# A change to a kernel

A Trainium2 kernel in raw Bass. Each change is traced through the code before it is run; then its result is given, and at the end why.

## The inputs

From the reference program:

~~~python
D_MODEL = 1024
BATCH = 1
SEQ = 1024
DEPTH = 1
GRID_W = 64
CTX_LEN = 256
HEAD_DIM = 64
N_Q_HEADS = 12
N_KV_HEADS = 4
Q_PER_KV = N_Q_HEADS // N_KV_HEADS
ATTN_WIDTH = N_Q_HEADS * HEAD_DIM
KV_WIDTH = N_KV_HEADS * HEAD_DIM
N_FOURIER_GROUPS = 4
FOURIER_GROUP_DIM = 64
FOURIER_WIDTH = N_FOURIER_GROUPS * FOURIER_GROUP_DIM
MIX_WIDTH = FOURIER_WIDTH + ATTN_WIDTH
IN_WIDTH = FOURIER_WIDTH + ATTN_WIDTH + 2 * KV_WIDTH
Q_BLOCK = 128
ROPE_BASE = 10000.0
N_EXPERTS = 16
EC_CAPACITY_FACTOR = 2
D_EXPERT = 2048
N_MOD = 6
NORM_EPS = 1e-6
kernel_name = "hymba_fnet_gqa_ec_moe_dit"
_drawn_inputs = setup_inputs
def setup_inputs(seed: int = 0) -> dict:
    key = jax.random.key(seed)
    ks = jax.random.split(key, 20)
    f32 = jnp.float32
    nrm = lambda k, shp, s: jax.random.normal(k, shp, f32) * s
    return {
        "x": nrm(ks[0], (BATCH, SEQ, D_MODEL), 1.0),
        "c": nrm(ks[1], (BATCH, D_MODEL), 1.0),
        "ctx": nrm(ks[2], (BATCH, CTX_LEN, D_MODEL), 1.0),
        "c_ctx": nrm(ks[3], (D_MODEL,), 1.0),
        "w_mod": nrm(ks[4], (DEPTH, D_MODEL, N_MOD * D_MODEL), 0.5 * D_MODEL ** -0.5),
        "b_mod": nrm(ks[5], (DEPTH, N_MOD * D_MODEL), 0.02),
        "norm_mix_g": 1.0 + nrm(ks[6], (DEPTH, D_MODEL), 0.1),
        "norm_ffn_g": 1.0 + nrm(ks[7], (DEPTH, D_MODEL), 0.1),
        "w_in": nrm(ks[8], (DEPTH, D_MODEL, IN_WIDTH), D_MODEL ** -0.5),
        "w_four": nrm(ks[9], (DEPTH, N_FOURIER_GROUPS, FOURIER_GROUP_DIM, FOURIER_GROUP_DIM), FOURIER_GROUP_DIM ** -0.5),
        "q_norm_g": 1.0 + nrm(ks[10], (DEPTH, HEAD_DIM), 0.1),
        "k_norm_g": 1.0 + nrm(ks[11], (DEPTH, HEAD_DIM), 0.1),
        "w_out": nrm(ks[12], (DEPTH, MIX_WIDTH, D_MODEL), MIX_WIDTH ** -0.5),
        "w_router": nrm(ks[13], (DEPTH, D_MODEL, N_EXPERTS), D_MODEL ** -0.5),
        "w_gate": nrm(ks[14], (DEPTH, N_EXPERTS, D_MODEL, D_EXPERT), D_MODEL ** -0.5),
        "w_up": nrm(ks[15], (DEPTH, N_EXPERTS, D_MODEL, D_EXPERT), D_MODEL ** -0.5),
        "w_down": nrm(ks[16], (DEPTH, N_EXPERTS, D_EXPERT, D_MODEL), D_EXPERT ** -0.5),
        "final_norm_g": 1.0 + nrm(ks[17], (D_MODEL,), 0.1),
    }
def setup_inputs(seed=0):
    import zlib
    import numpy as np
    out = dict(_drawn_inputs(seed))
    spreads = {}
    factors = {'ctx': 8.0,
     'c_ctx': 3.504,
     'b_mod': 4.156,
     'norm_mix_g': 4.409,
     'norm_ffn_g': 3.05,
     'q_norm_g': 8.0,
     'k_norm_g': 8.0}
    for name, (base, spread) in spreads.items():
        noise = np.random.default_rng([zlib.crc32(name.encode()), seed]).standard_normal(out[name].shape)
        drawn = base * np.exp(spread * noise) if base else spread * noise
        out[name] = __import__('jax').numpy.asarray(drawn.astype(out[name].dtype))
    for name, factor in factors.items():
        out[name] = (out[name] * factor).astype(out[name].dtype)
    return out
~~~

## The kernel

This version passes the check below. Parts that the changes do not touch are left out, as marked.

~~~python
from contextlib import ExitStack
import numpy as np
import concourse.bass as bass
from concourse import mybir
P = 128
D = 1024
N = 1024
L = 256
HD = 64
NQ, NKV = 12, 4
REP = NQ // NKV
FG, FD = 4, 64
FW = FG * FD
QW, KW = NQ * HD, NKV * HD
IN = FW + QW + 2 * KW
QK = QW + KW
# ... lines 17 to 23 left out
KD = D // P
TL, TC = N // P, L // P
TS = TL + TC
KEYS = N + L
HALF = N // 2 + 1
UC = 512
UM = 256
# ... lines 31 to 39 left out
def constants():
    n, m = np.arange(N)[:, None], np.arange(HALF)[None, :]
    turn = 2 * np.pi * ((n * m) % N) / N
# ... lines 43 to 45 left out
    two = np.eye(P // FD)
# ... lines 47 to 54 left out
    rope = np.stack([cos, sin]).astype(np.float32)
    return {"dft": dft, "chan": chan, "rope": rope}
def build(nc, a, out):
    ctx = ExitStack()
    def dram(name, shape, dt):
        return nc.dram_tensor(name, shape, dt, kind="Internal").ap()
    def sem(name):
        return ctx.enter_context(nc.semaphore(name))
    def sb(name, shape, dt=F32, where=ctx):
        return where.enter_context(nc.sbuf_tensor(name, shape, dt))
    x_d = a["x"].rearrange("b (t p) d -> (b t) p d", p=P)
    ctx_d = a["ctx"].rearrange("b (t p) d -> (b t) p d", p=P)
    out_d = out.rearrange("b (t p) d -> (b t) p d", p=P)
    w_mod = a["w_mod"][0].rearrange("(k p) n -> p k n", p=P)
    w_in = a["w_in"][0].rearrange("(k p) n -> p k n", p=P)
# ... lines 70 to 72 left out
    def row(v):
        return v.partition_broadcast(P)
    q_d = dram("q_scratch", [TL, P, NQ * 2 * P], F32)
    h2_d = dram("h2_scratch", [N, D], F32)
    acc_d = dram("acc_scratch", [N, D], F32)
    with ctx:
        psum = ctx.enter_context(nc.psum_tensor("banks", [P, 8, 512], F32))
        ident = sb("ident", [P, P])
        ones = sb("ones", [P, P])
        rows = sb("rows", [P, 4, D])
        G1, SH2, SC2, G2 = range(4)
        aff = sb("aff", [E, N])
        eps_c = sb("eps_c", [P, 2])
        K = ExitStack()
        ks = sb("ks", [P, NKV, KEYS], F32R, K)
        vs = sb("vs", [P, TS, NKV, 2, HD], F32R, K)
        f_tok = sb("f_tok", [P, TL, FW], F32, K)
        y_t = sb("y_t", [P, 2, N], F32, K)
        A = ExitStack()
        unit = [sb(f"unit{i}", [P, KD, UM], F32, A) for i in range(2)]
        win = sb("win", [P, KD, IN], F32, A)
        vec = sb("vec", [5 * KD, P], F32, A)
        c_sig = sb("c_sig", [P, KD, 2], F32, A)
        bg_col = sb("bg_col", [P, 3 * KD], F32, A)
        bm_col, g_col = bg_col[:, 0:2 * KD], bg_col[:, 2 * KD:3 * KD]
        mod_col = sb("mod_col", [P, 2, 2, KD], F32, A)
        xt = sb("xt", [P, D], F32, A)
        xn = sb("xn", [P, D], F32, A)
        junk = sb("junk", [P, D], mybir.dt.bfloat16, A)
        ht = [sb(f"ht{i}", [P, KD, P], F32, A) for i in range(2)]
        stat = sb("stat", [P, 4], F32, A)
        prj = sb("prj", [P, IN], F32, A)
        g_qk = sb("g_qk", [P, 2, HD], F32, A)
        rope = sb("rope", [P, 2, TL, HD], F32, A)
        sq = sb("sq", [P, QK], F32, A)
# ... lines 108 to 150 stand in the diff
            def _(sp):
                for r, v in ((0, a["c"].rearrange("b (k p) -> (b k) p", p=P)), (KD, a["c_ctx"].rearrange("(k p) -> k p", p=P)),
# ... lines 153 to 191 stand in the diff
                pool.memset(ones[:, :], 1.0)
                pool.memset(eps_c[:, 0:1], -0.5)
                pool.memset(eps_c[:, 1:2], EPS * D)
                pool.wait_ge(s["pool_order"], 1)
                pool.affine_select(out=ident[:, :], in_=ident[:, :], compare_op=ALU.not_equal, fill=1.0,
                                   base=0, pattern=[[-1, P]], channel_multiplier=1).then_inc(s["ident_done"], 1)
# ... lines 198 to 210 stand in the diff
                    after(pool, s["hl_done"], n)
                    pool.tensor_tensor(sq[:, c0:QK], prj[:, FW + c0:FW + QK], prj[:, FW + c0:FW + QK], ALU.mult).then_inc(s["pool_qk"], 1)
                    pool.tensor_copy(vs[:, n, :, 0, :], prj[:, FW + QK:IN].rearrange("p (h d) -> p h d", d=HD)).then_inc(s["pool_v"], 1)
                    if kind == "lat":
                        pool.tensor_copy(f_tok[:, n - TC, :], prj[:, 0:FW]).then_inc(s["f_done"], 1)
                    pool.wait_ge(s["ss16_done"], n + 1)
                    after(pool, s["hl_done"], n)
# ... lines 218 to 233 stand in the diff
                        act.wait_ge(s["cols_done"], 2)
                    j = 1 if kind == "ctx" else 0
                    for k in range(KD // 2):
                        i = act.activation(ht[par][:, k, :], psum[:, XT, k * P:(k + 1) * P], ACT.Identity,
                                           scale=mod_col[:, 0, j, k:k + 1], bias=mod_col[:, 1, j, k:k + 1])
                    i.then_inc(s["hTa"], 1)
                def two(n, par, kind):
                    act.wait_ge(s["proj_done"], n + 1)
                    c0 = 0 if kind == "lat" else FW + QW
                    after(act, s["pool_v"], n)
                    after(act, s["v_done"], n)
                    if not isinstance(n, int) or n > TC:
                        act.wait_ge(s["f_done"], n - TC)
                    pj = psum[:, PJ:PJ + 3, :].rearrange("p a n -> p (a n)")
                    act.activation(prj[:, c0:IN], pj[:, c0:IN], ACT.Copy).then_inc(s["prj_done"], 1)
                def three(n, par, kind):
# ... lines 250 to 267 stand in the diff
                def link(ins):
                    order[0] += 1
                    ins.then_inc(s["dve_order"], 1)
# ... lines 271 to 277 stand in the diff
                    link(dve.tensor_tensor(mod_col[:, 0, j, :], cols[:, 1, j, :], bg_col[:, KD:2 * KD], ALU.add))
                    i = dve.scalar_tensor_tensor(out=mod_col[:, 0, j, :], in0=mod_col[:, 0, j, :], scalar=1.0,
# ... lines 280 to 292 stand in the diff
                    for k in range(KD // 2, KD):
# ... lines 294 to 300 stand in the diff
                    if kind == "ctx":
                        base = first_order + n * CH["ctx"]
                    else:
                        base = first_order + TC * CH["ctx"] + (n - TC) * CH["lat"]
                    count = [0]
                    def chain(ins):
                        count[0] += 1
                        ins.then_inc(s["dve_order"], 1)
                        dve.wait_ge(s["dve_order"], base + count[0])
                    def hv(ap):
                        return ap.rearrange("p (h d) -> p h d", d=HD)
                    dve.wait_ge(s["prj_done"], n + 1)
                    dve.wait_ge(s["pool_v"], n + 1)
                    dve.tensor_tensor(vs[:, n, :, 1, :], hv(prj[:, FW + QK:IN]), vs[:, n, :, 0, :].bitcast(F32), ALU.subtract)
                    if kind == "lat":
                        dve.tensor_tensor(hv(qkn[:, 0:QW]), hv(prj[:, FW:FW + QW]),
                                          g_qk[:, 0, :].unsqueeze(1).broadcast_to([P, NQ, HD]), ALU.mult)
                    dve.tensor_tensor(hv(qkn[:, QW:QK]), hv(prj[:, FW + QW:FW + QK]),
                                      g_qk[:, 1, :].unsqueeze(1).broadcast_to([P, NKV, HD]), ALU.mult).then_inc(s["v_done"], 1)
                    dve.wait_ge(s["pool_qk"], n + 1)
                    dve.tensor_reduce(ss[:, 0, h0:NH], hv(sq[:, c0:QK]), AX, ALU.add).then_inc(s["ss16_done"], 1)
                    dve.wait_ge(s["rstd16_done"], n + 1)
                    chain(dve.tensor_tensor(hv(qkn[:, c0:QK]), hv(qkn[:, c0:QK]),
                                            ss[:, 0, h0:NH].unsqueeze(2).broadcast_to([P, nh, HD]), ALU.mult))
                    v = qkn
                    if kind == "lat":
                        t = n - TC
                        q5 = qkn[:, :].rearrange("p (h g s d) -> p h g s d", g=2, s=2, d=HD // 4)
                        r5 = rot[:, :].rearrange("p (h g s d) -> p h g s d", g=2, s=2, d=HD // 4)
                        for half in range(2):
                            tab = rope[:, 1, t, :].rearrange("p (g s d) -> p g s d", g=2, s=2)[:, :, half, :]
                            i = dve.tensor_tensor(r5[:, :, :, half, :], q5[:, :, :, 1 - half, :],
                                                  tab.unsqueeze(1).broadcast_to([P, NH, 2, HD // 4]), ALU.mult)
                        chain(i)
                        chain(dve.tensor_tensor(hv(qkn[:, :]), hv(qkn[:, :]),
                                                rope[:, 0, t, :].unsqueeze(1).broadcast_to([P, NH, HD]), ALU.mult))
                        chain(dve.tensor_tensor(rot[:, :], rot[:, :], qkn[:, :], ALU.add))
                        v = rot
                    if kind == "ctx":
                        after(dve, s["qkt_done"], n)
                    else:
                        after(dve, s["qkt_done"], (n - TC) * QTG + TC)
                    if kind == "lat":
                        vq = hv(v[:, 0:QW]).unsqueeze(2).broadcast_to([P, NQ, 2, HD])
                        dve.tensor_copy(hlq[:, :, 0, :, :], vq)
                    chain(dve.tensor_copy(hlk[:, :, 0, :], hv(v[:, QW:QK])))
                    if kind == "lat":
                        dve.tensor_tensor(hlq[:, :, 1, :, :], vq, hlq[:, :, 0, :, :].bitcast(F32), ALU.subtract)
# ... lines 349 to 375 stand in the diff
            @block.tensor
            def _(pe):
                pe.wait_ge(s["ident_done"], 1)
                pe.wait_ge(s["small_in"], 16 * 4)
                pe.transpose(psum[:, 6, 0:5 * KD], vec[:, :], ident[0:5 * KD, 0:5 * KD]).then_inc(s["vec_t"], 1)
# ... lines 381 to 393 stand in the diff
                    for k in range(KD):
                        i = pe.transpose(psum[:, XT + k // 4, (k % 4) * P:(k % 4 + 1) * P], xn[:, k * P:(k + 1) * P], ident[:, :])
                        if k % 4 == 3:
                            i.then_inc(s["xT_done"], 1)
# ... lines 398 to 444 stand in the diff
        K.close()
        nc_phase_m(nc, ctx, sem, sb, a, psum, ident, rows, aff, eps_c, h2_d, acc_d, w_gate, w_up, w_down, out_d)
def after(eng, sem_, v):
    if not (isinstance(v, int) and v <= 0):
        eng.wait_ge(sem_, v)
def nc_phase_b(nc, ctx, sem, sb, a, K, psum, ident, ones, rows, aff, eps_c, ks, vs, f_tok, y_t,
               q_d, h2_d, acc_d, x_d):
    G1, SH2, SC2, G2 = range(4)
    F = ExitStack()
    dft = sb("dft", [P, 2, TL, HALF + 1], F32, F)
    chan = sb("chan", [P, 3, P], F32, F)
    wf = sb("wf", [P, 2, P], F32, F)
    ab = sb("ab", [P, 2, 3, P], F32, F)
    gt = sb("gt", [P, 2, 2, HALF + 1], F32, F)
    s = {n: sem("f_" + n) for n in ("wf_zero", "chan_in", "dft_in", "ab_mm", "ab_done", "g_mm", "g_done", "y_mm", "y_done")}
    with nc.Block() as block:
        @block.sync
        def _(sp):
            for i in range(2):
# ... lines 464 to 485 left out
        def _(act):
            for c in range(2):
                for i in range(2):
                    act.wait_ge(s["g_mm"], 2 * c + i + 1)
                    act.activation(gt[:, c, i, 0:HALF - 1], psum[:, 2 * c + i, :], ACT.Copy).then_inc(s["g_done"], 1)
            for c in range(2):
                act.wait_ge(s["y_mm"], 3 * c + 1)
                act.activation(y_t[:, c, 0:HALF - 1], psum[:, 2 * c, :], ACT.Copy).then_inc(s["y_done"], 1)
# ... lines 494 to 541 left out
    s = {n: sem("b_" + n) for n in (
# ... lines 543 to 546 left out
    CH = [(0, 512), (512, 1024), (1024, KEYS)]
# ... lines 548 to 582 left out
    with nc.Block() as block:
        @block.sync
        def _(sp):
            sp.dma_start(wrt[:, :, :], a["w_router"][0].rearrange("(k p) e -> p k e", p=P)).then_inc(s["w_in"], 16)
            wo = a["w_out"][0]
            for g in range(NKV):
                half = (g % 2) * HD
                sp.dma_start(wout[half:half + HD, 3 * (g // 2):3 * (g // 2) + REP, :],
                             wo[FW + g * REP * HD:FW + (g + 1) * REP * HD, :].rearrange("(r p) n -> p r n", p=HD)).then_inc(s["w_in"], 16)
            sp.dma_start(wout[:, 6:8, :], wo[0:FW, :].rearrange("(k p) n -> p k n", p=P)).then_inc(s["w_in"], 16)
            def step(t, prev, cur):
                if cur:
                    after(sp, s["s_done"], t * NS)
                    sp.dma_start(qt[:, :, :, :].rearrange("p h a n -> p (h a n)").bitcast(F32), q_d[t]).then_inc(s["q_in"], 16)
                if prev:
                    after(sp, s["x2_done"], (t - 1) * 2)
                    sp.dma_start(xr[:, :], x_d[t - 1]).then_inc(s["x_in"], 16)
                    sp.wait_ge(s["x2_done"], t * 2)
                    sp.dma_start(acc_d.rearrange("(t p) d -> t p d", p=P)[t - 1], x2[:, :]).then_inc(s["x2_out"], 16)
                    sp.wait_ge(s["h2b"], t)
                    sp.dma_start(h2_d.rearrange("(t p) d -> t p d", p=P)[t - 1], h2[:, :]).then_inc(s["h2_out"], 16)
            schedule(step, sp)
            sp.wait_ge(s["x2_out"], 16 * TL)
            sp.wait_ge(s["h2_out"], 16 * TL)
        @block.gpsimd
        def _(pool):
            def step(t, prev, cur):
                use = use_numbers(prev, cur)
                if prev:
                    after(pool, s["x2_done"], 2 * (t - 1))
                    pool.tensor_copy(mix[:, 6:8, :], y_t[:, :, bass.ds((t - 1) * P, P)]).then_inc(s["ymix_done"], 1)
                for i in range(NQ):
                    if cur:
                        g, r = i // 3, i % 3
                        if r == 0:
                            if f"R{i}" in use:
                                pool.wait_ge(s["misc_mm"], misc(t, use[f"R{i}"]) + 1)
                        pool.wait_ge(s["rden_done"], NQ * t + i + 1)
                        pool.tensor_tensor(diag[g % 2][:, r, :], ident[:, :], rden[:, i:i + 1].broadcast_to([P, P]), ALU.mult).then_inc(s["diag_done"], 1)
                    if prev and i == 6:
                        pool.wait_ge(s["ss_done"], t)
                        pool.tensor_tensor(st2[:, 1:2], st2[:, 0:1], eps_c[:, 1:2], ALU.add).then_inc(s["mean"], 1)
                        pool.wait_ge(s["mean"], t)
                        pool.tensor_tensor(st2[:, 2:3], st2[:, 1:2], eps_c[:, 0:1], ALU.pow).then_inc(s["rstd_done"], 1)
            schedule(step, pool)
        @block.scalar
        def _(act):
            def step(t, prev, cur):
                use = use_numbers(prev, cur)
                fl = flushes(prev, cur)
                for i in range(NQ):
                    if i in fl:
# ... lines 635 to 637 left out
                        if fl[i] % 2 == 0:
                            act.activation(oth[0:HD, :], psum[HD:P, OB, 0:REP * P], ACT.Copy).then_inc(s["oth_done"], 1)
                        else:
                            act.activation(oth[HD:P, :], psum[0:HD, OB, 0:REP * P], ACT.Copy).then_inc(s["oth_done"], 1)
                        act.wait_ge(s["misc_mm"], misc(t, use[f"R{i}"]) + 1)
                        after(act, s["mix_done"], G)
                        act.activation(rbc[:, :], psum[:, MB, 0:REP * P], ACT.Copy).then_inc(s["misc_free"], 1)
                    ex = list(range(NCH)) if cur else []
                    its = items(i, prev, cur)
                    while ex or its:
                        if its:
# ... lines 649 to 653 left out
                            act.activation(pth[:, k % 4, :], psum[:, PTB + k % 2, 0:REP * P], ACT.Copy).then_inc(s["hi_done"], 1)
# ... lines 655 to 665 left out
                    if prev and i == 8:
                        act.wait_ge(s["misc_mm"], misc(t, use["HT0"]) + 1)
                        after(act, s["neg_done"], t - 1)
                        act.activation(h2t[:, 0:4, :].rearrange("p k n -> p (k n)"), psum[:, MB, :], ACT.Copy).then_inc(s["misc_free"], 1)
                    if prev and i == 9:
                        act.wait_ge(s["misc_mm"], misc(t, use["HT1"]) + 1)
                        act.activation(h2t[:, 4:8, :].rearrange("p k n -> p (k n)"), psum[:, MB, :], ACT.Copy).then_inc(s["misc_free"], 1)
# ... lines 673 to 680 left out
                    if prev and i == 11:
                        act.wait_ge(s["misc_mm"], misc(t, use["AF"]) + 1)
                        act.activation(aff[:, bass.ds((t - 1) * P, P)], psum[0:E, MB, 0:P], ACT.Copy).then_inc(s["misc_free"], 1)
            schedule(step, act)
        @block.vector
        def _(dve):
            def step(t, prev, cur):
# ... lines 688 to 690 left out
                base = 0 if isinstance(t, int) and t == 0 else PER0 + (t - 1) * PER
                count = [0]
                def chain(ins):
                    count[0] += 1
                    ins.then_inc(s["dve_order"], 1)
                    dve.wait_ge(s["dve_order"], base + count[0])
                for i in range(NQ):
# ... lines 698 to 705 left out
                    if i in fl:
                        G = 4 * t + fl[i]
                        par = fl[i] % 2
# ... lines 709 to 711 left out
                        dve.tensor_tensor(osum[h, :], psum[h, OB, 0:REP * P], oth[h, :], ALU.add).then_inc(s["osum_done"], 1)
# ... lines 713 to 729 left out
                    if prev and i in (4, 5):
# ... lines 731 to 733 left out
                        if j == 0:
                            dve.wait_ge(s["x_in"], 16 * t)
                            after(dve, s["x2_out"], 16 * (t - 1))
                            after(dve, s["h2a"], t - 1)
                        dve.tensor_tensor(x2[:, c], psum[:, MB, :], rows[:, G1, c], ALU.mult).then_inc(s["misc_free"], 1)
                        dve.wait_ge(s["misc_free"], misc(t, use[f"OP{j}"]) + 1)
                        dve.tensor_tensor(x2[:, c], x2[:, c], xr[:, c], ALU.add).then_inc(s["x2_done"], 1)
                    if prev and i == 6:
# ... lines 742 to 746 left out
                        dve.tensor_tensor(h2[:, :], h2[:, :], rows[:, SH2, :], ALU.add).then_inc(s["h2b"], 1)
# ... lines 748 to 757 left out
        def _(pe):
            pe.wait_ge(s["w_in"], 16 * 6)
            def step(t, prev, cur):
# ... lines 761 to 776 left out
                for i in range(NQ):
                    if cur:
                        for c, (lo, hi) in enumerate(CH):
# ... lines 780 to 784 left out
                            pe.matmul(o, qt[:, i, 1, :], ks[:, i // 3, lo:hi], start=False, stop=True).then_inc(s["s_done"], 1)
# ... lines 786 to 828 left out
                    if prev and i == 11:
                        misc_free("AF")
                        pe.transpose(psum[0:E, MB, 0:P], lg[:, 0, :], ident[:, :]).then_inc(s["misc_mm"], 1)
            schedule(step, pe)
    B.close()
def nc_phase_m(nc, ctx, sem, sb, a, psum, ident, rows, aff, eps_c, h2_d, acc_d, w_gate, w_up, w_down, out_d):
    G1, SH2, SC2, G2 = range(4)
    M = ExitStack()
    NU = 4
    CH = KD * UC // 2
    NJ = DE // UC
    unit = [sb(f"munit{i}", [P, KD * UC], F32, M) for i in range(NU)]
# ... lines 841 to 860 left out
    s = {n: sem("m_" + n) for n in (
# ... lines 862 to 864 left out
    unit_in = [sem(f"munit_in{i}") for i in range(NU)]
    NX = 4
    xa_in = [sem(f"xa_in{i}") for i in range(NX)]
    xa_out = [sem(f"xa_out{i}") for i in range(NX)]
# ... lines 869 to 872 left out
    with nc.Block() as block:
        @block.sync
        def _(sp):
            def load(e, k, src, cols):
                dst = unit[k % NU][:, :].rearrange("p (k n) -> p k n", n=cols)
# ... lines 878 to 883 left out
                sp.dma_start(dst, src).then_inc(unit_in[k % NU], 16)
# ... lines 885 to 904 left out
        def _(pool):
            pool.wait_ge(s["cols_done"], 2)
            pool.memset(carry[:, :], 0.0).then_inc(s["carried"], 1)
            def carrier(n):
                pool.wait_ge(s["carried"], n + 1)
                pool.tensor_tensor(carry[:, 1:2], carry[:, 0:1], carry[:, 0:1], ALU.add).then_inc(s["carried"], 1)
            def gather(e):
                after(pool, s["x_in"], 16 * e)
                pool.tensor_copy(idx_g[:, :], icol[:, bass.ds(e, 1)]).then_inc(s["idx_g"], 1)
# ... lines 914 to 916 left out
                pool.indirect_dma_start(out=xe[:, :], out_offset=None, in_=h2_d,
                                        in_offset=bass.IndirectOffsetOnAxis(ap=idx_g[:, 0:1], axis=0)).then_inc(s["x_in"], 16)
            def scatter(e):
                after(pool, s["y_out"], 16 * e)
                pool.tensor_copy(idx_s[:, :], icol[:, bass.ds(e, 1)])
                pool.tensor_copy(gate_s[:, :], gcol[:, bass.ds(e, 1)]).then_inc(s["sel_done"], 1)
# ... lines 923 to 925 left out
                pool.indirect_dma_start(out=acc_d, out_offset=bass.IndirectOffsetOnAxis(ap=idx_s[:, 0:1], axis=0),
                                        in_=ysc[:, :], in_offset=None, compute_op=ALU.add).then_inc(s["y_out"], 16)
# ... lines 928 to 934 left out
            for t in range(TL):
                pool.wait_ge(s["a_done"], t + 1)
                pool.tensor_tensor(fst[:, t, 1:2], fst[:, t, 0:1], eps_c[:, 1:2], ALU.add).then_inc(s["mean"], 1)
# ... lines 938 to 940 left out
        def _(act):
            def x_part(e, half):
                act.wait_ge(s["x_mm"], 2 * e + half + 1)
                after(act, s["up_mm"], NJ * e)
                act.activation(x_hi[:, 4 * half:4 * half + 4, :].rearrange("p k n -> p (k n)"), psum[:, XB, :], ACT.Copy).then_inc(s["x_a"], 1)
# ... lines 946 to 957 left out
            def turn(e, j):
                st = NJ * e + j
                act.wait_ge(s["ht_mm"], st + 1)
                if not (isinstance(e, int) and e == 0 and j < 2):
                    act.wait_ge(s["down_mm"], st - 1)
                act.activation(hidt[j % 2][:, :, :].rearrange("p k n -> p (k n)"), psum[:, HB, :], ACT.Copy).then_inc(s["ht_done"], 1)
# ... lines 964 to 998 left out
        def _(dve):
# ... lines 1000 to 1010 left out
            dve.tensor_copy(gcol[:, :], psum[:, 0, 0:E]).then_inc(s["cols_done"], 1)
            dve.tensor_copy(icol[:, :], psum[:, 1, 0:E]).then_inc(s["cols_done"], 1)
# ... lines 1013 to 1034 left out
            def expert(e, first, last):
                for j in range(NJ):
                    ahead = j < NJ - 1 or not last
# ... lines 1038 to 1063 left out
        def _(pe):
# ... lines 1065 to 1095 left out
            def turn(e, j):
                st = NJ * e + j
                pe.wait_ge(s["hid_done"], st + 1)
                after(pe, s["ht_done"], st)
                for k in range(4):
                    i = pe.transpose(psum[:, HB, k * P:(k + 1) * P], hid[j % 2][:, k * P:(k + 1) * P], ident[:, :])
                i.then_inc(s["ht_mm"], 1)
# ... lines 1103 to 1154 left out
~~~

## The check

Each version is built for the chip and then run in the instruction-level simulator with its race detector on. The run must end, and the outputs must be finite and agree with the reference within bounds. A version can fail by a data race, a semaphore race, a deadlock, NaN or inf, wrong values, a read of memory that it has not written, or a refusal by the build. The simulator fills memory that was never written with NaN and refuses most reads of bytes that still belong to an earlier tile.

## Change 1, to the kernel above

~~~diff
--- before.py
+++ after.py
@@ -108,43 +108,42 @@
         ss = sb("ss", [P, 4, NH], F32, A)
         qkn = sb("qkn", [P, QK], F32, A)
         rot = sq
-        c_wide = prj[:, 0:KD * P].rearrange("p (k n) -> p k n", n=P)
+        c_wide = xt[:, :].rearrange("p (k n) -> p k n", n=P)
         hlq = sb("hlq", [P, NQ, 2, 2, HD], F32R, A)
         hlk = sb("hlk", [P, NKV, 2, HD], F32R, A)
         qst = sb("qst", [P, NQ, 2, P], F32, A)
+        c_rows = qst[0:2, :, :, :].rearrange("p h a n -> p (h a n)")
+        row_unit = [unit[i][:, :, :] for i in range(2)] + [win[:, :, i * UM:(i + 1) * UM] for i in range(6)]
         s = {n: sem(n) for n in (
-            "ident_done", "f_done", "small_in", "tables_in", "vec_t", "silu_done", "wide_done", "cols_done",
+            "ident_done", "f_done", "small_in", "tables_in", "vec_t", "silu_done", "wide_done", "c_row_done", "c_col_done", "cols_done",
             "win_in", "x_in", "ss_done", "rstd_done", "xn_done", "xT_done", "hTa", "hTb", "proj_done",
             "prj_done", "pool_qk", "ss16_done", "rstd16_done", "hl_done", "pool_v", "v_done", "qkt_done",
             "qkt_act", "qkt_dve", "q_out", "row_mm", "row_done", "unit_used", "norm_row_in",
             "mean_done", "dve_order", "pool_order", "eps_done")}
         unit_in = [sem(f"unit_in{i}") for i in range(2)]
+        row_in = [sem(f"row_in{i}") for i in range(8)]
         NC_UNITS, NR_UNITS = 2 * D // UM, 4 * D // UM
-        def pipeline(eng, one, two, three, early=False):
-            def step(s_, par, first, mid, last):
-                if first:
-                    one(s_ + 1, 1 - par, first)
-                if last and early:
-                    three(s_ - 1, 1 - par, last)
-                if mid:
-                    two(s_, par, mid)
-                if last and not early:
-                    three(s_ - 1, 1 - par, last)
-            step(-1, 1, "ctx", None, None)
-            step(0, 0, "ctx", "ctx", None)
-            step(1, 1, "lat", "ctx", "ctx")
-            step(2, 0, "lat", "lat", "ctx")
-            step(3, 1, "lat", "lat", "lat")
-            step(4, 0, "lat", "lat", "lat")
+        def pipeline(eng, stages):
+            def step(s_, par):
+                for stage, ahead in stages:
+                    n = s_ + ahead
+                    if not isinstance(n, int):
+                        stage(n, (par + ahead) % 2, "lat")
+                    elif 0 <= n < TS:
+                        stage(n, n % 2, "ctx" if n < TC else "lat")
+            for s_ in range(-2, 4):
+                step(s_, s_ % 2)
             with eng.Fori(0, (TS - 6) // 2) as pair:
-                step(2 * pair + 5, 1, "lat", "lat", "lat")
-                step(2 * pair + 6, 0, "lat", "lat", "lat")
-            step(TS - 1, 1, None, "lat", "lat")
-            step(TS, 0, None, None, "lat")
+                step(2 * pair + 4, 0)
+                step(2 * pair + 5, 1)
+            for s_ in range(TS - 2, TS + 2):
+                step(s_, s_ % 2)
         def after(eng, sem_, v):
             if not (isinstance(v, int) and v <= 0):
                 eng.wait_ge(sem_, v)
         XT, PJ, QT = 0, 2, 5
+        ROW_BANKS = (0, 1, 7, 2, 3, 4)
+        EARLY = 5
         QTG = 7
         with nc.Block() as block:
             @block.sync
@@ -153,39 +152,47 @@
                              (2 * KD, a["b_mod"][0][0:2 * D].rearrange("(k p) -> k p", p=P)),
                              (4 * KD, a["norm_mix_g"][0].rearrange("(k p) -> k p", p=P))):
                     sp.dma_start(vec[r:r + v.shape[0], :], v).then_inc(s["small_in"], 16)
+                sp.dma_start(xt[:, :], ctx_d[0]).then_inc(s["x_in"], 16)
                 for u in range(NC_UNITS):
                     if u >= 2:
                         sp.wait_ge(s["unit_used"], u - 1)
                     sp.dma_start(unit[u % 2][:, :, :], w_mod[:, :, u * UM:(u + 1) * UM]).then_inc(unit_in[u % 2], 16)
-                    if u == 1:
+                for c in (2, 1, 0):
+                    sp.dma_start(win[:, :, c * 512:(c + 1) * 512], w_in[:, :, c * 512:(c + 1) * 512]).then_inc(s["win_in"], 16)
+                    if c == 2:
                         sp.dma_start(g_qk[:, 0, :], row(a["q_norm_g"][0])).then_inc(s["tables_in"], 16)
                         sp.dma_start(g_qk[:, 1, :], row(a["k_norm_g"][0])).then_inc(s["tables_in"], 16)
-                        sp.dma_start(rope[:, :, :, :], a["rope"].rearrange("a (t p) d -> p a t d", p=P)).then_inc(s["tables_in"], 16)
-                def one(n, par, kind):
-                    after(sp, s["xn_done"], n)
+                        sp.dma_start(rope[:, :, :, :], a["rope"].rearrange("a (t p) d -> p a t d", p=P)).then_inc(s["q_out"], 16)
+                def mod_unit(u):
+                    sp.dma_start(row_unit[u % 8], w_mod[:, :, (NC_UNITS + u) * UM:(NC_UNITS + u + 1) * UM]).then_inc(row_in[u % 8], 16)
+                def prep(n, par, kind):
+                    if isinstance(n, int) and n == 0:
+                        return
                     src = ctx_d[n] if kind == "ctx" else x_d[n - TC]
+                    sp.wait_ge(s["xn_done"], n)
                     sp.dma_start(xt[:, :], src).then_inc(s["x_in"], 16)
-                    if isinstance(n, int) and n == 0:
-                        sp.dma_start(win[:, :, :], w_in).then_inc(s["win_in"], 16)
-                def two(n, par, kind):
-                    pass
+                    if isinstance(n, int) and n == TC + 1:
+                        sp.dma_start(rows[:, :, :].rearrange("p a d -> p (a d)"), row(a["b_mod"][0][2 * D:6 * D])).then_inc(s["norm_row_in"], 16)
+                        sp.wait_ge(s["unit_used"], NC_UNITS)
+                        mod_unit(0)
+                        mod_unit(1)
                 def three(n, par, kind):
                     if kind == "lat":
-                        t = n - TC
-                        sp.wait_ge(s["qkt_act"], (n + 1) * 4)
-                        sp.wait_ge(s["qkt_dve"], t * 3 + 3)
-                        sp.dma_start(q_d[t], qst[:, :, :, :].rearrange("p h a n -> p (h a n)")).then_inc(s["q_out"], 16)
-                pipeline(sp, one, two, three)
-                sp.dma_start(rows[:, :, :].rearrange("p a d -> p (a d)"), row(a["b_mod"][0][2 * D:6 * D])).then_inc(s["norm_row_in"], 16)
-                sp.wait_ge(s["hl_done"], TS)
-                sp.dma_start(sq[:, 0:D], row(a["norm_ffn_g"][0])).then_inc(s["norm_row_in"], 16)
-                for u in range(NC_UNITS, NC_UNITS + NR_UNITS):
-                    if u < NC_UNITS + 2:
-                        sp.wait_ge(s["unit_used"], u - 1)
-                    else:
-                        sp.wait_ge(s["row_mm"], u - 1 - NC_UNITS)
-                    sp.dma_start(unit[u % 2][:, :, :], w_mod[:, :, u * UM:(u + 1) * UM]).then_inc(unit_in[u % 2], 16)
-                sp.wait_ge(s["q_out"], 16 * TL)
+                        dst, act_count, dve_count = q_d[n - TC], (n + 1) * 4, (n + 1) * 3
+                        sp.wait_ge(s["qkt_act"], act_count)
+                        sp.wait_ge(s["qkt_dve"], dve_count)
+                        sp.dma_start(dst, qst[:, :, :, :].rearrange("p h a n -> p (h a n)")).then_inc(s["q_out"], 16)
+                    if isinstance(n, int) and n == TS - 2:
+                        sp.wait_ge(s["proj_done"], TS)
+                        for u in range(2, 8):
+                            mod_unit(u)
+                        sp.wait_ge(s["xT_done"], 2 * TS)
+                        sp.dma_start(xn[:, :], row(a["norm_ffn_g"][0])).then_inc(s["norm_row_in"], 16)
+                pipeline(sp, ((prep, 2), (three, -2)))
+                for u in range(8, NR_UNITS):
+                    sp.wait_ge(s["row_mm"], u - 7)
+                    mod_unit(u)
+                sp.wait_ge(s["q_out"], 16 * (TL + 1))
             @block.gpsimd
             def _(pool):
                 pool.memset(ident[:, :], 0.0).then_inc(s["pool_order"], 1)
@@ -198,13 +205,13 @@
                 pool.memset(ss[:, 2, :], -0.5)
                 pool.memset(ss[:, 3, :], EPS * HD).then_inc(s["eps_done"], 1)
                 pool.wait_ge(s["eps_done"], 1)
-                def one(n, par, kind):
+                def prep(n, par, kind):
                     pool.wait_ge(s["ss_done"], n + 1)
                     after(pool, s["xn_done"], n)
                     pool.tensor_tensor(stat[:, 1:2], stat[:, 0:1], eps_c[:, 1:2], ALU.add).then_inc(s["mean_done"], 1)
                     pool.wait_ge(s["mean_done"], n + 1)
                     pool.tensor_tensor(stat[:, 2:3], stat[:, 1:2], eps_c[:, 0:1], ALU.pow).then_inc(s["rstd_done"], 1)
-                def two(n, par, kind):
+                def norm(n, par, kind):
                     c0 = 0 if kind == "lat" else QW
                     h0 = c0 // HD
                     pool.wait_ge(s["prj_done"], n + 1)
@@ -218,16 +225,20 @@
                     pool.tensor_tensor(ss[:, 1, h0:NH], ss[:, 0, h0:NH], ss[:, 3, h0:NH], ALU.add).then_inc(s["eps_done"], 1)
                     pool.wait_ge(s["eps_done"], n + 2)
                     pool.tensor_tensor(ss[:, 0, h0:NH], ss[:, 1, h0:NH], ss[:, 2, h0:NH], ALU.pow).then_inc(s["rstd16_done"], 1)
-                pipeline(pool, one, two, lambda n, par, kind: None)
+                pipeline(pool, ((norm, -1), (prep, 2)))
             @block.scalar
             def _(act):
                 act.wait_ge(s["vec_t"], 1)
                 act.activation(c_sig[:, :, :].rearrange("p k j -> p j k"),
                                psum[:, 6, 0:2 * KD].rearrange("p (j k) -> p j k", k=KD), ACT.Silu).then_inc(s["silu_done"], 1)
-                def one(n, par, kind):
+                for u in range(NC_UNITS):
+                    act.wait_ge(s["unit_used"], u + 1)
+                    act.activation(c_rows[:, u * UM:(u + 1) * UM], psum[0:2, u % 2, 0:UM], ACT.Copy).then_inc(s["c_row_done"], 1)
+                def prep(n, par, kind):
                     act.wait_ge(s["x_in"], 16 * (n + 1))
                     after(act, s["rstd_done"], n)
                     act.activation(junk[:, :], xt[:, :], ACT.Square, accum_out=stat[:, 0:1]).then_inc(s["ss_done"], 1)
+                def turn(n, par, kind):
                     act.wait_ge(s["xT_done"], 2 * n + 1)
                     after(act, s["proj_done"], n - 1)
                     if isinstance(n, int) and n == 0:
@@ -250,18 +261,17 @@
                     base = (n - TC) * QTG + TC
                     if kind == "ctx":
                         act.wait_ge(s["qkt_done"], n + 1)
-                        act.activation(ks[:, :, bass.ds(n * P, P)],
-                                       psum[:, QT + 0, :].rearrange("p (h n) -> p h n", n=P), ACT.Copy).then_inc(s["qkt_act"], 4)
+                        act.activation(ks[:, 0:2, bass.ds(n * P, P)],
+                                       psum[:, QT, 0:2 * P].rearrange("p (h n) -> p h n", n=P), ACT.Copy).then_inc(s["qkt_act"], 4)
                         return
-                    if not (isinstance(n, int) and n == TC):
-                        act.wait_ge(s["q_out"], (n - TC) * 16)
+                    act.wait_ge(s["q_out"], (n - TC + 1) * 16)
                     for j in range(0, QTG, 2):
                         act.wait_ge(s["qkt_done"], base + j + 1)
                         src = psum[:, QT, :].rearrange("p (h n) -> p h n", n=P)
                         dst = ks[:, :, bass.ds(n * P, P)] if j == 0 else \
                             qst[:, 2 * (j - 1):2 * j, :, :].rearrange("p h a n -> p (h a) n")
                         act.activation(dst, src, ACT.Copy).then_inc(s["qkt_act"], 1)
-                pipeline(act, one, two, three)
+                pipeline(act, ((turn, 1), (three, -2), (prep, 2), (two, 0)))
             @block.vector
             def _(dve):
                 order = [0]
@@ -271,7 +281,7 @@
                     dve.wait_ge(s["dve_order"], order[0])
                 dve.wait_ge(s["silu_done"], 1)
                 link(dve.tensor_copy(bg_col[:, :], psum[:, 6, 2 * KD:5 * KD]))
-                dve.wait_ge(s["unit_used"], NC_UNITS)
+                dve.wait_ge(s["c_col_done"], 1)
                 cols = psum[:, 7, 0:4 * KD].rearrange("p (m k j) -> p m j k", k=KD, j=2)
                 for j in range(2):
                     dve.tensor_tensor(mod_col[:, 1, j, :], cols[:, 0, j, :], bg_col[:, 0:KD], ALU.add)
@@ -280,13 +290,13 @@
                                                  in1=g_col, op0=ALU.add, op1=ALU.mult)
                     i.then_inc(s["cols_done"], 1)
                 dve.wait_ge(s["cols_done"], 2)
-                dve.wait_ge(s["tables_in"], 16 * 3)
                 first_order = order[0]
                 CH = {"lat": 5, "ctx": 2}
-                def one(n, par, kind):
+                def prep(n, par, kind):
                     dve.wait_ge(s["rstd_done"], n + 1)
                     after(dve, s["xT_done"], 2 * n)
                     dve.tensor_scalar(xn[:, :], xt[:, :], stat[:, 2:3], ROOT, ALU.mult, ALU.mult).then_inc(s["xn_done"], 1)
+                def turn(n, par, kind):
                     dve.wait_ge(s["xT_done"], 2 * n + 2)
                     after(dve, s["proj_done"], n - 1)
                     j = 1 if kind == "ctx" else 0
@@ -294,7 +304,13 @@
                         i = dve.tensor_scalar(ht[par][:, k, :], psum[:, XT + 1, (k - KD // 2) * P:(k - KD // 2 + 1) * P],
                                               mod_col[:, 0, j, k:k + 1], mod_col[:, 1, j, k:k + 1], ALU.mult, ALU.add)
                     i.then_inc(s["hTb"], 1)
-                def two(n, par, kind):
+                def norm(n, par, kind):
+                    if isinstance(n, int) and n == 0:
+                        dve.wait_ge(s["tables_in"], 16 * 2)
+                        dve.wait_ge(s["q_out"], 16)
+                    if isinstance(n, int) and n == TS - 2:
+                        dve.wait_ge(s["xn_done"], TS)
+                        dve.tensor_copy(c_wide, c_sig[:, :, 0:1].broadcast_to([P, KD, P])).then_inc(s["wide_done"], 1)
                     c0 = 0 if kind == "lat" else QW
                     h0 = c0 // HD
                     nh = NH - h0
@@ -349,27 +365,27 @@
                     dve.tensor_tensor(hlk[:, :, 1, :], hv(v[:, QW:QK]), hlk[:, :, 0, :].bitcast(F32), ALU.subtract).then_inc(s["hl_done"], 1)
                     assert count[0] == CH[kind]
                 def three(n, par, kind):
+                    base = (n - TC) * QTG + TC
                     if kind == "ctx":
+                        dve.wait_ge(s["qkt_done"], n + 1)
+                        dve.tensor_copy(ks[:, 2:4, bass.ds(n * P, P)],
+                                        psum[:, QT + 1, 0:2 * P].rearrange("p (h n) -> p h n", n=P)).then_inc(s["qkt_dve"], 3)
                         return
-                    base = (n - TC) * QTG + TC
-                    if not (isinstance(n, int) and n == TC):
-                        dve.wait_ge(s["q_out"], (n - TC) * 16)
+                    dve.wait_ge(s["q_out"], (n - TC + 1) * 16)
                     for j in range(1, QTG, 2):
                         dve.wait_ge(s["qkt_done"], base + j + 1)
                         dve.tensor_copy(qst[:, 2 * (j - 1):2 * j, :, :].rearrange("p h a n -> p (h a n)"),
                                         psum[:, QT + 1, :]).then_inc(s["qkt_dve"], 1)
-                pipeline(dve, one, two, three, early=True)
-                dve.wait_ge(s["f_done"], TL)
-                dve.tensor_copy(c_wide, c_sig[:, :, 0:1].broadcast_to([P, KD, P])).then_inc(s["wide_done"], 1)
+                pipeline(dve, ((turn, 1), (three, -2), (norm, -1), (prep, 2)))
                 dve.wait_ge(s["norm_row_in"], 32)
                 end = first_order + TC * CH["ctx"] + TL * CH["lat"]
                 order[0] = end
                 for u in range(NR_UNITS):
                     r = rows[:, u * UM // D, u * UM % D:u * UM % D + UM]
                     dve.wait_ge(s["row_mm"], u + 1)
-                    i = dve.tensor_tensor(r, psum[:, u % 2, 0:UM], r, ALU.add).then_inc(s["row_done"], 1)
+                    i = dve.tensor_tensor(r, psum[:, ROW_BANKS[u % 6], 0:UM], r, ALU.add).then_inc(s["row_done"], 1)
                 dve.wait_ge(s["row_done"], NR_UNITS)
-                dve.scalar_tensor_tensor(out=rows[:, SC2, :], in0=rows[:, SC2, :], scalar=1.0, in1=sq[:, 0:D],
+                dve.scalar_tensor_tensor(out=rows[:, SC2, :], in0=rows[:, SC2, :], scalar=1.0, in1=xn[:, :],
                                          op0=ALU.add, op1=ALU.mult).then_inc(s["row_done"], 1)
                 dve.wait_ge(s["row_done"], NR_UNITS + 1)
                 dve.tensor_scalar(rows[:, SC2, :], rows[:, SC2, :], ROOT, None, ALU.mult)
@@ -381,13 +397,17 @@
                 pe.wait_ge(s["silu_done"], 1)
                 for u in range(NC_UNITS):
                     pe.wait_ge(unit_in[u % 2], 16 * (u // 2 + 1))
-                    for j in range(UM // P):
-                        col = (u * (UM // P) + j) * 2
-                        for k in range(KD):
-                            i = pe.matmul(psum[:, 7, col:col + 2], unit[u % 2][:, k, j * P:(j + 1) * P], c_sig[:, k, :],
-                                          start=(k == 0), stop=(k == KD - 1))
+                    if u >= 2:
+                        pe.wait_ge(s["c_row_done"], u - 1)
+                    for k in range(KD):
+                        i = pe.matmul(psum[0:2, u % 2, 0:UM], c_sig[:, k, :], unit[u % 2][:, k, :],
+                                      start=(k == 0), stop=(k == KD - 1))
                     i.then_inc(s["unit_used"], 1)
-                def one(n, par, kind):
+                pe.wait_ge(s["c_row_done"], NC_UNITS)
+                for b in range(2 * KD):
+                    i = pe.transpose(psum[:, 7, 2 * b:2 * b + 2], c_rows[:, b * P:(b + 1) * P], ident[0:2, 0:2])
+                i.then_inc(s["c_col_done"], 1)
+                def turn(n, par, kind):
                     pe.wait_ge(s["xn_done"], n + 1)
                     after(pe, s["hTa"], n)
                     after(pe, s["hTb"], n)
@@ -398,47 +418,54 @@
                 def two(n, par, kind):
                     pe.wait_ge(s["hTa"], n + 1)
                     pe.wait_ge(s["hTb"], n + 1)
-                    if isinstance(n, int) and n == 0:
-                        pe.wait_ge(s["win_in"], 16)
+                    if isinstance(n, int) and n in (0, TC):
+                        pe.wait_ge(s["win_in"], 16 if n == 0 else 48)
                     after(pe, s["prj_done"], n)
                     for c in ((1, 0, 2) if kind == "lat" else (2,)):
                         for k in range(KD):
                             i = pe.matmul(psum[:, PJ + c, :], ht[par][:, k, :], win[:, k, c * 512:(c + 1) * 512],
                                           start=(k == 0), stop=(k == KD - 1))
                     i.then_inc(s["proj_done"], 1)
+                def mod_row(u):
+                    if u == 0:
+                        pe.wait_ge(s["wide_done"], 1)
+                        pe.wait_ge(s["hTa"], TS)
+                        pe.wait_ge(s["hTb"], TS)
+                    if u == 3:
+                        pe.wait_ge(s["prj_done"], TS)
+                    pe.wait_ge(row_in[u % 8], 16 * (u // 8 + 1))
+                    if u >= 6:
+                        pe.wait_ge(s["row_done"], u - 5)
+                    for k in range(KD):
+                        i = pe.matmul(psum[:, ROW_BANKS[u % 6], 0:UM], c_wide[:, k, :], row_unit[u % 8][:, k, :],
+                                      start=(k == 0), stop=(k == KD - 1))
+                    i.then_inc(s["row_mm"], 1)
                 def three(n, par, kind):
+                    if isinstance(n, int) and n == TS - 1:
+                        for u in range(EARLY):
+                            mod_row(u)
                     pe.wait_ge(s["hl_done"], n + 1)
                     q32 = hlq[:, :, :, :, :].rearrange("p h a b d -> p (h a b d)").bitcast(F32)
                     k32 = hlk[:, :, :, :].rearrange("p h a d -> p (h a d)").bitcast(F32)
                     for j in range(QTG if kind == "lat" else 1):
-                        if j % 2 == 0:
-                            if j == 0:
-                                after(pe, s["qkt_act"], n * 4)
-                            else:
-                                pe.wait_ge(s["qkt_act"], n * 4 + j // 2)
-                        elif j == 1:
-                            after(pe, s["qkt_dve"], (n - TC) * 3)
-                        else:
-                            pe.wait_ge(s["qkt_dve"], (n - TC) * 3 + j // 2)
+                        if j == 0:
+                            after(pe, s["qkt_act"], n * 4)
+                            after(pe, s["qkt_dve"], n * 3)
+                        elif j % 2 == 0:
+                            pe.wait_ge(s["qkt_act"], n * 4 + j // 2)
+                        elif j > 1:
+                            pe.wait_ge(s["qkt_dve"], n * 3 + j // 2)
                         for b in range(4):
                             if j == 0:
                                 src = k32[:, b * P:(b + 1) * P]
                             else:
                                 src = q32[:, (4 * (j - 1) + b) * P:(4 * (j - 1) + b + 1) * P]
-                            i = pe.transpose(psum[:, QT + j % 2, b * P:(b + 1) * P], src, ident[:, :])
+                            bank, col = (QT + b // 2, b % 2) if kind == "ctx" else (QT + j % 2, b)
+                            i = pe.transpose(psum[:, bank, col * P:(col + 1) * P], src, ident[:, :])
                         i.then_inc(s["qkt_done"], 1)
-                pipeline(pe, one, two, three)
-                pe.wait_ge(s["wide_done"], 1)
-                for u in range(NR_UNITS):
-                    pe.wait_ge(unit_in[u % 2], 16 * ((u + NC_UNITS) // 2 + 1))
-                    if u >= 2:
-                        pe.wait_ge(s["row_done"], u - 1)
-                    else:
-                        pe.wait_ge(s["hTa"], TS)
-                        pe.wait_ge(s["hTb"], TS)
-                    for k in range(KD):
-                        i = pe.matmul(psum[:, u % 2, 0:UM], c_wide[:, k, :], unit[u % 2][:, k, :], start=(k == 0), stop=(k == KD - 1))
-                    i.then_inc(s["row_mm"], 1)
+                pipeline(pe, ((three, -2), (turn, 1), (two, 0)))
+                for u in range(EARLY, NR_UNITS):
+                    mod_row(u)
         A.close()
         nc_phase_b(nc, ctx, sem, sb, a, K, psum, ident, ones, rows, aff, eps_c, ks, vs, f_tok, y_t,
                    q_d, h2_d, acc_d, x_d)
~~~

### Trace

1. Hunks in order.
 - Allocation: `c_wide` moves from `prj` to `xt`. `c_rows` aliases `qst[0:2]`. `row_unit` is 2 `unit` buffers plus 6 slices of `win`. Semaphores `c_row_done`, `c_col_done` and `row_in[8]` are new. `pipeline` takes (stage, ahead) lists, and `ROW_BANKS` and `EARLY` appear.
 - SP: `xt` of tile 0 loads early; `win` arrives in three column loads; `rope` counts on `q_out`; modulation loads use `row_in`; the ffn norm row goes to `xn`.
 - Pool: stages `norm` at -1, `prep` at +2.
 - Act: copies `c_rows`; context K copy split with DVE; order turn, three, prep, two.
 - DVE: waits `c_col_done`; `norm` writes `c_wide` at n = TS-2; order turn, three, norm, prep.
 - PE: conditioning matmuls swap operands, 16 transposes follow; `mod_row`; order three, turn, two.

2. Pipeline trips. TS=10, TC=2. Python steps s=-2..3, Fori(0,2) gives 2·pair+4 and +5, that is 4..7, then s=8..11. In the loop, n runs from s-2=2 (all lat) to s+2=9, so kind "lat" is right and within range. Parity: step(2·pair+4,0) with ahead 1 gives 1, matching n odd; ahead -2 gives (0-2)%2=0. Stage prep n=TS-1 occurs at s=7, inside the loop. `isinstance` specials: n==TC+1=3 prep at s=1, outside; norm n=8 at s=9, outside; three n=8 at s=10, outside; three n=9 at s=11; two n=TC at s=2. All special cases are in straight Python.

3. Conditioning. PE matmul out `psum[0:2, u%2, 0:256]`, stationary `c_sig[:,k,:]` [128,2], moving 256 columns, K=128. NC_UNITS=8. Unit u≥2 waits `c_row_done` u-1, the copy of unit u-2. Act waits `unit_used` u+1 and copies into `c_rows[:, u*256..]`, total 2048; `qst` row is 12·2·128=3072, enough. SP's reload waits `unit_used` u-1. Then 16 transposes of [2,128] into `psum[:,7,2b:2b+2]`, identity 2x2. Reader view "(m k j)": column m·16+k·2+j, b=m·8+k, matches. Bank 6 is read by `bg_col` and Silu, apart.

4. Small waits before. `c_sig` written as [p,k,j], waited by silu_done. `bg_col` is written by DVE through `link`. `ident` ready. `vec` transposed. Act's `x_in` count: first load of `xt` is tile 0, `x_in`=16(n+1) holds for tile n.

5. `xt` stream. SP prep n waits `xn_done` n, when xn of n-1 has read `xt`. Did Act's Square on `xt` finish? xn waits `rstd_done`, which follows `ss_done`. Closed. Two loads in flight on `x_in`? The next waits xn, which follows the full count. SP stays in order.

6. `win_in`: three loads share one semaphore. Order c=2,1,0. For n=0 PE waits 16 and reads only columns 1024:1536. All three can be in flight together, because no wait stands between the dma_starts. The Trainium skill's DMA page warns that with several DMAs in flight on one semaphore, a wait for a partial total can pass before the first has fully landed, since completion is not FIFO per issuing engine. Is the value 16 reachable by other increments? Yes: load c=1 or c=0 can supply increments toward 16. Does anything else order c=2 before PE's read? PE's two(0) waits `hTa`, `hTb`, `win_in`≥16. Nothing else in two(0) names that load; what PE has learned by then from turn(1)'s wait for `xn_done` 2 is not traced here. The intervening `tables_in` and `rope` DMAs have no waits in SP either. SP's next wait is `xn_done` in prep n=1, after all issues. Unless turn(1)'s wait orders the loads, the wait for 16 can be met by the wrong DMA: this is a candidate semaphore race.

7. Does the passing code have the same form? `small_in` takes four DMAs and is waited at 64, a total; `tables_in` three at 48, a total. In phase B, `w_in` has 1+4+1=6 loads and is waited at 96, the total. `norm_row_in` is waited at 32, the total. Loads elsewhere that are waited partially, such as `unit_in[u%2]`, have one semaphore per slot, and each reload of `unit` follows a `unit_used` or `row_mm` wait. So the printed passing code keeps a partial wait away from concurrent DMAs, and `x_in`, `q_in` issue one at a time. The 16-of-48 wait is a new shape.

8. `q_out` with `rope`: rope is first at 16. DVE norm(0) waits `q_out`≥16. The next `q_out` increment is q_d[0], after `qkt_dve` of n=2, which is behind norm(0). So only rope can meet 16. Act three(2) waits 16, then 32 needs q_d[0]. Closed.

9. `norm_row_in`: two loads, total 32 waited by DVE. `tables_in` 32 total. `row_in[i]`: second use u≥8 waits `row_mm` u-7, after mod_row(u-8) consumed the first. Closed.

10. mod_unit early: units 0,1 go to `unit0/1` after `unit_used` 8, when PE finished. Units 2..7 fill `win` columns 0:1536 after `proj_done` 10. SP issues these in three(8) at s=10, and waits for `qkt_act` 36 first. IN=256+768+512=1536, fits.

11. `c_wide` in `xt`, written at norm(8), s=9, after `xn_done` 10, the last reader; program order on DVE has prep(9) at s=7. Size 8·128=1024. `xn` receives the norm row after `xT_done` 20. Fine. PE `mod_row(0)` in three(9) waits `wide_done`, `hTa`, `hTb` 10: banks 0, 1 free. Bank 7 was read for cols before. u=3,4 use banks 2,3 after `prj_done` 10. Bank 4 is u=5. No deadlock: `wide_done` precedes hl_done(8), which precedes `hl_done` 10; DVE norm(9) does not wait on rows. `row_done` for u≥6 comes after DVE's pipeline, and PE reaches those after three(9).

12. QT banks and counts. Context: transposes b=0,1 go to bank 5, b=2,3 to bank 6; DVE reads bank 6, `qkt_dve` +3, Act reads bank 5, +4. three(0) writes bank 6 first time; earlier bank 6 reads (Silu, bg_col) precede. Lat j=0 waits n·4 and n·3; j=2 waits n·4+1; j=3 waits n·3+1; DVE does j=1,3,5. Consistent.
 SP waits (n+1)·4 and (n+1)·3. `qst` first lat write follows `c_rows` transposes: through PE order to three(2), closed by `qkt_done`.

13. Order-related cycles at start: PE at s=-1 does turn(0) and needs `xn_done` 1; DVE prep(0) at s=-2, Pool prep(0), Act prep(0) stand there too. At s=0, PE three none, turn(1), two(0); turn(1) needs DVE prep(1) at s=-1, which waits `xT_done` 2 from turn(0). Act at s=-1: turn(0), prep(1). Fine. At s=1, DVE turn(2) waits `proj_done` 1 from two(0), then norm(0) waits `prj_done` 1 from Act two(0) at s=0. PE three(0) at s=2 precedes turn(3). Act two(n) waits `v_done` n and `pool_v` n; norm(n-1) at s=n, same step, before DVE prep, after turn(n+1), which needs PE turn only. No loop appears.

14. Ranking. The only access that this trace leaves open is PE's read of `win` columns 1024:1536 guarded by `win_in`≥16 while three DMAs post to `win_in`. The detector judges ordering rather than luck. The forecast is a semaphore race. The lesser doubt is whether the detector treats same-queue DMA increments as ordered.

Verdict before the run: it fails with a semaphore race (chance of passing: 22 in 100).

### Result

The version deadlocked.

~~~text
DeadlockException: Deadlock detected!
simulate(): machine quiescent with 13 timeline(s) still parked — deadlock:
  Core 0: ACT waits for PE, PE waits for ACT.
  The program has branches, so an instruction said to be still to come may never run.
  Core 0: ACT is stuck at I-461 (RegisterAlu, just before kernel.py:248): xT_done (Sem115) is 10 and must be >= 11. PE I-1410 (Matmult, kernel.py:415) would add 1, but comes 30 instructions after I-1368, where PE is stuck; 5 more instructions would add to it.
  Core 0: PE is stuck at I-1368 (Matmult, kernel.py:464): qkt_act (Sem127) is 8 and must be >= 9. ACT I-485 (Activation, kernel.py:273) would add 1, but comes 8 instructions after I-461, where ACT is stuck; 23 more instructions would add to it.
  Core 0: DVE is stuck at I-746 (RegisterAlu, just before kernel.py:304): xT_done (Sem115) is 10 and must be >= 12. PE I-1410 (Matmult, kernel.py:415) would add 1, but comes 30 instructions after I-1368, where PE is stuck; 5 more instructions would add to it.
  Core 0: PL is stuck at I-283 (EventSemaphore, just before kernel.py:225): ss16_done (Sem121) is 3 and must be >= 4. DVE I-791 (TensorReduce, kerne
~~~

## Trying a fix

ACT needs `xT_done` 11, which is 2·5+1, so it stands in turn(5) at s=4. PE needs `qkt_act` 9, which is 4·2+1, so it stands at j=2 of three(2), same step. The new PE list runs three(s-2) before turn(s+1); ACT and DVE run turn(s+1) before three(s-2). ACT copies j=0 only after a turn that PE has yet to issue. DVE waits for `xT_done` 12 likewise; PL waits for DVE, and the message is cut there. Context tiles have only j=0, so they escaped. A repair can give all three engines one relative order; the PE list is the only odd one. Separately, step 6's partial `win_in` wait is replaced: the first column load gets its own count by being exchanged with `rope` on `q_out`.

~~~diff
--- before.py
+++ after.py
@@ -159,9 +159,9 @@
                     sp.dma_start(unit[u % 2][:, :, :], w_mod[:, :, u * UM:(u + 1) * UM]).then_inc(unit_in[u % 2], 16)
                 for c in (2, 1, 0):
-                    sp.dma_start(win[:, :, c * 512:(c + 1) * 512], w_in[:, :, c * 512:(c + 1) * 512]).then_inc(s["win_in"], 16)
+                    sp.dma_start(win[:, :, c * 512:(c + 1) * 512], w_in[:, :, c * 512:(c + 1) * 512]).then_inc(s["q_out" if c == 2 else "win_in"], 16)
                     if c == 2:
                         sp.dma_start(g_qk[:, 0, :], row(a["q_norm_g"][0])).then_inc(s["tables_in"], 16)
                         sp.dma_start(g_qk[:, 1, :], row(a["k_norm_g"][0])).then_inc(s["tables_in"], 16)
-                        sp.dma_start(rope[:, :, :, :], a["rope"].rearrange("a (t p) d -> p a t d", p=P)).then_inc(s["q_out"], 16)
+                        sp.dma_start(rope[:, :, :, :], a["rope"].rearrange("a (t p) d -> p a t d", p=P)).then_inc(s["tables_in"], 16)
                 def mod_unit(u):
                     sp.dma_start(row_unit[u % 8], w_mod[:, :, (NC_UNITS + u) * UM:(NC_UNITS + u + 1) * UM]).then_inc(row_in[u % 8], 16)
@@ -307,6 +307,5 @@
                 def norm(n, par, kind):
                     if isinstance(n, int) and n == 0:
-                        dve.wait_ge(s["tables_in"], 16 * 2)
-                        dve.wait_ge(s["q_out"], 16)
+                        dve.wait_ge(s["tables_in"], 16 * 3)
                     if isinstance(n, int) and n == TS - 2:
                         dve.wait_ge(s["xn_done"], TS)
@@ -420,5 +419,5 @@
                     pe.wait_ge(s["hTb"], n + 1)
                     if isinstance(n, int) and n in (0, TC):
-                        pe.wait_ge(s["win_in"], 16 if n == 0 else 48)
+                        pe.wait_ge(s["q_out"] if n == 0 else s["win_in"], 16 if n == 0 else 32)
                     after(pe, s["prj_done"], n)
                     for c in ((1, 0, 2) if kind == "lat" else (2,)):
@@ -464,5 +463,5 @@
                             i = pe.transpose(psum[:, bank, col * P:(col + 1) * P], src, ident[:, :])
                         i.then_inc(s["qkt_done"], 1)
-                pipeline(pe, ((three, -2), (turn, 1), (two, 0)))
+                pipeline(pe, ((turn, 1), (three, -2), (two, 0)))
                 for u in range(EARLY, NR_UNITS):
                     mod_row(u)
~~~

PE now issues turn(s+1) before three(s-2), so ACT and DVE pass their turns and reach the QT copies; turn needs only results of step s-1. `q_out` still starts with exactly one load, and q_d[0] follows PE's wait for it, so later totals hold. `tables_in` totals 48 and `win_in` 32, both waited in full. The remaining risk is a race later in the block or in the modulation tail that the deadlock hid. Chance of passing: 80 in 100.

The patched version passed the check.

The run confirms that one relative order of `turn` and `three` on PE, ACT and DVE ends the deadlock; that cures it. The three hunks that change `win_in`, `q_out` and `tables_in` were not tested alone, so their need is not proven, and the patched version was not run on a chip. Given up is PE's `three`-first order; the early start on the first column load stays. Moving `three` first on both ACT and DVE is another place to mend.

## Why change 1 failed

Two engines that hand work back and forth inside one stage must both reach it before either waits on a stage that the other issues later; this follows from each engine's program order. Before the change, `pipeline` ran `one` before `three` on PE, ACT and DVE alike. A chip would hang too: the waits are circular in the code, and the Trainium skill's PSUM page gives ScalarE and VectorE strict FIFO and TensorE program-order matmuls.

The trace in hindsight. Step 13 failed. It traced s=-2 to 2, where three handles context tiles or nothing, and concluded "No loop appears". It even noted "PE three(0) at s=2 precedes turn(3)", yet never compared that with ACT's and DVE's order. Its phrase "which needs PE turn only" overlooked that PE's turn sits behind PE's three. The first latent three, at s=4, would have shown it.

Step 12's sums (n·4+1, n·3+1) were right, but "Consistent" settled only values, not whether the incrementing instruction could be reached.

Steps 6 and 14 expected the failure at `win_in`. The failing run got past that wait with no race reported. The patched version gives each wait loads whose full count it awaits, so its pass does not tell whether the detector would have objected.

To carry over. When a change reorders pipeline stages per engine, write each engine's stage order side by side and check every wait within a tile at the first trip of each tile kind. Here the engines that handshake inside `three` had to reach it before waiting on a stage that PE issues after it.
